# A change to a kernel

A Trainium2 kernel in raw Bass. Each change is traced through the code before it is run; then its result is given, and at the end why.

## The inputs

From the reference program:

~~~python
D_MODEL = 1024
BATCH = 1
SEQ = 256
DEPTH = 2
N_MIXERS = 2
N_CONV_LAYERS = (DEPTH + 1) // 2
N_MLA_LAYERS = DEPTH // 2
N_DENSE_LAYERS = (DEPTH + 1) // 2
N_MOE_LAYERS = DEPTH // 2
CONV_WIDTH = 3
N_HEADS = 8
QK_NOPE_DIM = 128
QK_ROPE_DIM = 64
QK_HEAD_DIM = QK_NOPE_DIM + QK_ROPE_DIM
V_HEAD_DIM = 128
Q_LORA_RANK = 384
KV_LORA_RANK = 256
ROPE_THETA = 10000.0
Q_BLOCK = 128
D_FF_DENSE = 2816
N_EXPERTS = 8
TOP_K = 2
D_FF_EXPERT = 2048
EPS = 1e-6
DEPTH_2 = 1
CHUNK = 64
MEM_LEN = 256
FOX_HEADS = 8
FOX_HEAD_DIM = 64
FOX_WIDTH = FOX_HEADS * FOX_HEAD_DIM
POOL_WIDTH = D_MODEL - FOX_WIDTH
POOL_WINDOWS = (2, 4, 8, 16)
POOL_GROUPS = len(POOL_WINDOWS)
POOL_GROUP_DIM = POOL_WIDTH // POOL_GROUPS
IN_COLS = 3 * FOX_WIDTH + POOL_WIDTH + FOX_HEADS
MEM_HEADS = 4
MEM_HEAD_DIM = 128
MEM_WIDTH = MEM_HEADS * MEM_HEAD_DIM
D_FF = ((-(-8 * D_MODEL // 3) + 255) // 256) * 256
_drawn_inputs = setup_inputs
def setup_inputs(seed=0):
    out = dict(first_inputs(seed))
    for name, value in second_inputs(seed + 1).items():
        if name != "x":
            out[name + "_2"] = value
    return out
def setup_inputs(seed=0):
    import zlib
    import numpy as np
    out = dict(_drawn_inputs(seed))
    spreads = {}
    factors = {'mla_q_a_norm': 8.0,
     'mla_kv_a_norm': 6.504,
     'mla_q_norm': 8.0,
     'mla_k_norm': 7.701,
     'g_q_fox_2': 6.218,
     'g_k_fox_2': 8.0,
     'g_mem_q_2': 8.0,
     'g_mem_kv_2': 8.0,
     'g_q_mem_2': 8.0,
     'g_k_mem_2': 8.0,
     'g_ffn_2': 8.0}
    for name, (base, spread) in spreads.items():
        noise = np.random.default_rng([zlib.crc32(name.encode()), seed]).standard_normal(out[name].shape)
        drawn = base * np.exp(spread * noise) if base else spread * noise
        out[name] = __import__('jax').numpy.asarray(drawn.astype(out[name].dtype))
    for name, factor in factors.items():
        out[name] = (out[name] * factor).astype(out[name].dtype)
    return out
~~~

## The kernel

This version passes the check below. Parts that the changes do not touch are left out, as marked.

~~~python
from contextlib import ExitStack
import concourse.bass as bass
import numpy as np
from concourse import mybir
P = 128
F32 = mybir.dt.float32
F32R = mybir.dt.float32r
I32 = mybir.dt.int32
ALU = mybir.AluOpType
ACT = mybir.ActivationFunctionType
AX = mybir.AxisListType
D = 1024
KD = D // P
T = 2
# ... lines 15 to 23 left out
AHEAD = 3
EXPERT_RING = RING + 2
HEADS, NOPE, ROPE = 8, 128, 64
QK = NOPE + ROPE
Q_RANK, KV_RANK = 384, 256
KQ, KKV = Q_RANK // P, KV_RANK // P
DOWN_COLS = Q_RANK + KV_RANK + ROPE
E = 8
FE = 2048
GU_CHUNKS = 2 * KD
QUARTERS = FE // HALF
EXPERT_CHUNKS = GU_CHUNKS + FE // (2 * P)
SLOT_ROWS = E * P
FOX_HEADS, FOX_DIM = 8, 64
FOX = FOX_HEADS * FOX_DIM
WINDOWS = (2, 4, 8, 16)
MEM_HEADS, MEM_DIM = 4, 128
MEM = MEM_HEADS * MEM_DIM
NEG = -1e30
TURNED_JOBS, PUT_JOBS, OVER_JOBS = 6, 5, 7
TURN_BANKS = (2, 3, 6, 7)
# ... lines 45 to 51 stand in the diff
SPLIT_BESIDE = (0, 2, 4)
C_IDENT, C_MASK, C_BEFORE, C_UPTO, C_ONES, C_IOTA, C_FREQ, C_TIE, C_ASIDE, C_SEL = np.cumsum(
    [0, P, P, P, P, P, P, ROPE // 2, E, 2 * T]).tolist()
C_END = C_SEL + FOX_HEADS * P
def shape_constants():
    c = np.zeros((P, C_END), np.float32)
    row, col = np.arange(P)[:, None], np.arange(P)[None, :]
    c[:, C_IDENT:C_IDENT + P] = row == col
    c[:, C_MASK:C_MASK + P] = np.where(col <= row, 0.0, NEG)
    c[:, C_BEFORE:C_BEFORE + P] = row < col
    c[:, C_UPTO:C_UPTO + P] = row <= col
    c[:, C_ONES:C_ONES + P] = 1.0
    c[:, C_IOTA:C_IOTA + P] = col
    c[:, C_FREQ:C_FREQ + ROPE // 2] = np.float32(10000.0) ** (
        -np.arange(0, ROPE, 2, dtype=np.float32) / np.float32(ROPE))
    c[:, C_TIE:C_TIE + E] = E - np.arange(E)
# ... lines 68 to 85 left out
def weight_stream(A):
    def rows(w, k0, kn, c0, n):
        return w[k0 * P:(k0 + kn) * P, c0:c0 + n].rearrange("(k p) n -> p k n", p=P)
    def tall(name, w, k, c0, n):
        step = min(k, CHUNK // n)
        return [(name, rows(w, k0, step, c0, n), step, n) for k0 in range(0, k, step)]
    def wide(name, w, k):
        return [(name, rows(w, k0, 2, 0, D), 2, D) for k0 in range(0, k, 2)]
    def ffn(tag, gate, gate_at, up, up_at, down):
        out = []
        for c0, n in FF_GROUPS:
            out += tall(tag + "_up", gate, KD, gate_at + c0, n) + tall(tag + "_up", up, KD, up_at + c0, n)
        return out + wide(tag + "_down", down, KF)
    first = []
    for half in range(2):
        for part in (1, 2, 0):
# ... lines 102 to 108 stand in the diff
        first.append(("mla_ukv", rows(A["mla_w_ukv"][0], 0, KKV, q * D, D), KKV, D))
    for q in range(UQ_GROUPS):
        first.append(("mla_uq", rows(A["mla_w_uq"][0], 0, KQ, q * 2 * QK, 2 * QK), KQ, 2 * QK))
    first += wide("mla_out", A["mla_w_o"][0], KD)
    last = []
    for q in range(4):
        last += tall("fox_in", A["w_in_2"][0], KD, q * HALF, HALF)
    for q in range(2):
        last += tall("mem_kv", A["w_mem_kv_2"][0], KD, q * HALF, HALF)
    last += wide("fox_out", A["w_out_2"][0], KD)
    last += tall("mem_q", A["w_mem_q_2"][0], KD, 0, HALF)
    last += wide("mem_out", A["w_mem_out_2"][0], MEM // P)
    gu = A["w_gate_up_2"][0]
    last += ffn("ffn2", gu, 0, gu, FF, A["w_down_2"][0])
    return first, last
def by_half(j):
# ... lines 125 to 136 left out
def build(nc, A, out, upto=None):
# ... lines 138 to 147 left out
    with ExitStack() as ctx:
        sems = {}
        def sem(name):
            if name not in sems:
                sems[name] = ctx.enter_context(nc.semaphore(name))
            return sems[name]
# ... lines 154 to 178 left out
        rope_g = sb("rope_g", [P, 2, ROPE])
        pos_i = sb("pos_i", [P, T], I32)
        pos_f = sb("pos_f", [P, T])
        cos2 = sb("cos2", [P, T, 2, ROPE // 2])
        sin = sb("sin", [P, T, ROPE // 2])
        nsin = sb("nsin", [P, T, ROPE // 2])
# ... lines 185 to 198 left out
        region(gain_rows=[P, P], conv_c=[P, T, HALF], conv_v=[P, T, HALF], conv_b=[P, T, HALF],
               conv_t=[P, S], conv_y=[P, 4, S],
               yT_hi=([P, KD, S], F32R), yT_lo=([P, KD, S], F32R), vT=[P, KD, S + 2],
               angle=[P, 2, T, ROPE // 2], turns=[P, T, ROPE // 2])
# ... lines 203 to 206 left out
        region(dn=[P, T, DOWN_COLS], q=[P, T, HEADS * QK], kv=[P, T, HEADS * 2 * P],
               rope=[P, T, 2 * HEADS, ROPE], tmp=[P, MLA_TMP], cT_hi=([P, KQ + KKV, S], F32R),
               cT_lo=([P, KQ + KKV, S], F32R), qkT=[P, 2, 2 * S], ropeQ=[P, 2, 2, S], ropeK=[P, 2, S],
               mla_st=[P, 2, 4, 2],
               rope_cos=[P, 2, T, ROPE], rope_sin=[P, 2, T, ROPE],
               k_bias=[P, T],
               c_ss=[P, 4], c_root=[P, 4], c_rinv=[P, 4], rope_ss=[P, T],
               q_scale=[P, 2, T, HEADS], qk_ss=[P, T, 2 * HEADS], qk_root=[P, T, 2 * HEADS], qk_rinv=[P, T, 2 * HEADS])
# ... lines 215 to 237 left out
        bank = [ctx.enter_context(nc.psum_tensor(f"bank{i}", [P, HALF], F32)) for i in range(8)]
        block = ctx.enter_context(nc.Block())
        class Stream:
            def __init__(self, tag, chunks):
                self.chunks = chunks
                self.landed = [sem(f"{tag}_landed{i}") for i in range(RING)]
                self.high, self.low, self.used = sem(tag + "_high"), sem(tag + "_low"), sem(tag + "_used")
            def size(self, i):
                return self.chunks[i][2] * self.chunks[i][3] if i < len(self.chunks) else CHUNK
        W1, W2 = Stream("w1", first), Stream("w2", last)
        def load(i, stream, view, k, n):
            slot = i % RING
            if i >= RING:
                nc.sync.wait_ge(stream.low, i - RING + 1)
            nc.sync.dma_start(raw[:, slot, :k * n].rearrange("p (k n) -> p k n", k=k), view)\
                .then_inc(stream.landed[slot], 16)
# ... lines 254 to 267 left out
        def raw_of(i, stream):
            if stream is W1 and i >= MOE0:
                return expert_raw[(i - MOE0) % EXPERT_RING]
            return raw[:, i % RING, :]
        def split_high(i, e, stream):
            slot, n = i % RING, stream.size(i)
            if stream is W1 and i >= MOE0:
# ... lines 275 to 277 left out
            else:
                nc.scalar.wait_ge(stream.landed[slot], 16 * (i // RING + 1))
            if i >= RING:
                nc.scalar.wait_ge(stream.used, i - RING + 1 + EXPERT_CHUNKS * e)
            nc.scalar.activation(w_hi[:, slot, :n], raw_of(i, stream)[:, :n], ACT.Copy).then_inc(stream.high, 1)
        def split_low(i, e, stream):
            slot, n = i % RING, stream.size(i)
            nc.vector.wait_ge(stream.high, i + 1 + EXPERT_CHUNKS * e)
            nc.vector.tensor_tensor(w_lo[:, slot, :n], raw_of(i, stream)[:, :n], w_hi[:, slot, :n].bitcast(F32),
                                    ALU.subtract).then_inc(stream.low, 1)
        norm_parts = ["conv", "ffn1", "mla", "moe", "fox", "memkv", "mem", "ffn2"]
        per_norm, ffns = {p: 1 for p in norm_parts}, {"ffn1": 1, "ffn2": 1}
        heads = {"mla": HEADS, "fox": FOX_HEADS, "mem": MEM_HEADS}
# ... lines 291 to 296 left out
        gives |= {n: (1, heads) for n in ("scores_in_psum", "scores_ready", "exps_done", "probs_ready", "pT_turned", "pT",
                                          "values_in_psum", "value_high", "value_low")}
# ... lines 299 to 302 left out
        class Splitter:
            def __init__(self, split, stream, end):
                self.split, self.stream, self.end, self.done = split, stream, end, 0
            def ahead(self, i):
                while self.done < min(i + AHEAD + 1, self.end):
                    self.split(self.done, 0, self.stream)
                    self.done += 1
        ENDS1 = MOE0 + AHEAD if "moe" in parts else min(MOE0, start_of.get({"conv": "ffn1_up", "ffn1": "mla_down"}.get(parts[-1], ""), MOE0))
# ... lines 311 to 327 left out
        def per_feature(c, n):
            return c.unsqueeze(len(c.shape)).broadcast_to(list(c.shape) + [n])
# ... lines 330 to 454 left out
        def _(act):
# ... lines 456 to 458 left out
            w1, w2 = Splitter(split_high, W1, ENDS1), Splitter(split_high, W2, ENDS2)
            def used(w, i):
                w.ahead(i)
                act.wait_ge(w.stream.used, i + 1)
# ... lines 463 to 467 left out
            def norm(p, src, ready, gname, hi, ss, rt, between=None):
                table(ACT.Sqrt)
                for b in range(4):
                    act.wait_ge(sem("xT_turned"), before(p, "xT_turned") + b + 1)
                    for j in range(2):
                        k = 2 * b + j
                        ins = A_(hi[:, k, :], bank[4 + b][:, j * S:(j + 1) * S], ACT.Copy, scale=g(gname, k))
# ... lines 475 to 485 left out
            def ffn(p, w):
# ... lines 487 to 490 left out
                def act_high(group):
                    nonlocal turned
                    for j in range(FF_GROUPS[group][1] // S):
                        act.wait_ge(sem("act_turned"), before(p, "act_turned") + turned + 1)
                        b = 4 + 2 * (group % 2) + j
                        A_(hi[:, 2 * turned:2 * turned + 2, :].rearrange("p k s -> p (k s)"), bank[b][:, :],
                           ACT.Copy).then_inc(sem("act_high"), 1)
                        turned += 1
                i = first_chunk
                for group, (_, n) in enumerate(FF_GROUPS):
                    parts_of = KD // (CHUNK // n) if CHUNK // n < KD else 1
                    used(w, i + parts_of - 1)
# ... lines 503 to 513 left out
            def attention(p, n_heads, blocks, scale, turn, value_part, filler=None, turned=0):
                st, p_, pT = M[p + "_st"], M[p + "_p"], M[p + "_pT"]
                width = blocks[-1][1]
                def exps(h):
                    act.wait_ge(sem("scores_ready"), before(p, "scores_ready") + h + 1)
                    if h >= 2:
                        act.wait_ge(sem("pT_turned"), before(p, "pT_turned") + h - 1)
                    for t, (a, b) in enumerate(blocks):
                        ins = A_(p_[:, h % 2, a:b], bank[SCORE_BANKS[p][h % 2]][:, a:b], ACT.Exp,
                                 bias=st[:, h % 2, 1, t:t + 1], scale=scale(t, h), accum_out=st[:, h % 2, 2, t:t + 1])
                    ins.then_inc(sem("exps_done"), 1)
                def copy_turned(h):
                    act.wait_ge(sem("pT_turned"), before(p, "pT_turned") + h + 1)
                    if h >= 2:
                        act.wait_ge(sem("values_in_psum"), before(p, "values_in_psum") + h - 1)
                    A_(pT[:, h % 2, :], bank[7][:, :width], ACT.Copy).then_inc(sem("pT"), 1)
                def value_high(h):
                    act.wait_ge(sem("values_in_psum"), before(p, "values_in_psum") + h + 1)
                    dst, src = value_part(h, xT_hi)
                    A_(dst, src, ACT.Copy).then_inc(sem("value_high"), 1)
                def filled(h):
# ... lines 535 to 541 stand in the diff
            act.wait_ge(sem("gains_turned"), 1)
            A_(gain[:, :KD], bank[0][:, :KD], ACT.Copy).then_inc(sem("gains_ready"), 1)
            act.wait_ge(sem("gains_ready"), 1)
            norm("conv", x, x_ready["conv"], GAIN_OF["conv"], xT_hi, sumsq, root, lambda: w1.ahead(1 - AHEAD))
            w1.ahead(0)
            act.wait_ge(sem("gains_turned"), 2)
            A_(gain[:, KD:], bank[7][:, KD:N_GAINS], ACT.Copy).then_inc(sem("gains_ready"), 1)
            act.wait_ge(sem("angles"), 1)
            for j in range(2):
                A_(cos2[:, :, j, :], angle[:, 1, :, :], ACT.Sin)
            A_(sin[:, :, :], angle[:, 0, :, :], ACT.Sin).then_inc(sem("rope_tables"), 1)
            act.wait_ge(sem("rope_tables"), 1)
            A_(nsin[:, :, :], sin[:, :, :], ACT.Copy, scale=-1.0).then_inc(sem("rope_tables"), 1)
            act.wait_ge(sem("gains_ready"), 2)
            act.wait_ge(sem("rinv"), before("conv", "rinv") + 1)
            def conv_gate(q, buf, name):
                used(w1, 2 * q + 1)
                for t in range(T):
                    ins = A_(buf[:, t, :], bank[2 * (q % 2) + t][:, :], ACT.Copy, scale=rinv[:, t:t + 1])
                ins.then_inc(sem(name), 1)
            def conv_v_turned(half):
                for j in range(2):
                    act.wait_ge(sem("conv_v_turned"), 2 * half + j + 1)
                    k = 4 * half + 2 * j
                    A_(M["vT"][:, k:k + 2, 2:], bank[4 + j][:, :].rearrange("p (k s) -> p k s", k=2),
                       ACT.Copy).then_inc(sem("conv_vT"), 1)
            def conv_high(half):
                act.wait_ge(sem("conv_y_done"), 4 * half + 4)
                A_(M["yT_hi"][:, 4 * half:4 * half + 4, :], M["conv_y"][:, :, :], ACT.Copy)\
# ... lines 571 to 576 left out
            w1.ahead(9)
# ... lines 578 to 580 left out
            conv_v_turned(1)
            conv_high(1)
            w1.ahead(start_of["conv_out"] + 3)
            if "ffn1" in parts:
                ffn("ffn1", w1)
            if "mla" in parts:
                dn, q, kv, tmp = M["dn"], M["q"], M["kv"], M["tmp"]
                norm("mla", x, x_ready["mla"], GAIN_OF["mla"], xT_hi, sumsq, root)
                act.wait_ge(sem("rinv"), before("mla", "rinv") + 1)
                i, n = start_of["mla_down"], DOWN_COLS // 2
                def latents_high(b):
                    act.wait_ge(sem("mla_c_turned"), b + 1)
                    for at_, k in enumerate(LATENTS[b]):
                        gk = g("q_a", k) if k < KQ else g("kv_a", k - KQ)
                        ins = A_(M["cT_hi"][:, k, :], bank[4 + b][:, at_ * S:(at_ + 1) * S], ACT.Copy, scale=gk)
                    ins.then_inc(sem("mla_c_high"), 1)
# ... lines 597 to 607 stand in the diff
                    for j, (a, b) in enumerate(((0, Q_RANK), (Q_RANK, Q_RANK + KV_RANK))):
                        ins = A_(junk[:, t, a:b], dn[:, t, a:b], ACT.Square, accum_out=M["c_ss"][:, 2 * j + t:2 * j + t + 1])
                    ins.then_inc(sem("mla_c_squares"), 1)
                act.wait_ge(sem("mla_c_squares"), T)
                A_(M["c_root"][:, 0:2], M["c_ss"][:, 0:2], ACT.Sqrt, bias=eps[:, :], scale=1.0 / Q_RANK)
                A_(M["c_root"][:, 2:4], M["c_ss"][:, 2:4], ACT.Sqrt, bias=eps[:, :], scale=1.0 / KV_RANK)\
                    .then_inc(sem("mla_c_root"), 1)
                for t in range(T):
                    ins = A_(junk[:, t, Q_RANK + KV_RANK:DOWN_COLS], dn[:, t, Q_RANK + KV_RANK:], ACT.Square,
                             accum_out=M["rope_ss"][:, t:t + 1])
                ins.then_inc(sem("mla_rope_squares"), 1)
                act.wait_ge(sem("mla_rope_squares"), 1)
                for pair in range(HEADS // 2):
                    w1.ahead(start_of["mla_ukv"] + pair // 2)
                    act.wait_ge(sem("mla_kv_done"), pair + 1)
                    for h in (2 * pair, 2 * pair + 1):
                        for t in range(T):
                            ins = A_(junk[:, t, h * NOPE:(h + 1) * NOPE], kv[:, t, h * 2 * P:h * 2 * P + NOPE],
                                     ACT.Square, accum_out=M["qk_ss"][:, t, HEADS + h:HEADS + h + 1])
                    ins.then_inc(sem("mla_k_squares"), 1)
                act.wait_ge(sem("mla_k_squares"), HEADS // 2)
                act.wait_ge(sem("mla_k_bias"), 1)
                for t in range(T):
                    ins = A_(M["qk_root"][:, t, HEADS:], M["qk_ss"][:, t, HEADS:], ACT.Sqrt, bias=M["k_bias"][:, t:t + 1],
                             scale=1.0 / QK)
                ins.then_inc(sem("mla_qk_root"), 1)
                w1.ahead(start_of["mla_uq"])
                def turn(h):
# ... lines 636 to 638 left out
                    A_(M["qkT"][:, h % 2, :S], bank[4][:, :S], ACT.Copy, scale=g("q_nope"))
                    A_(M["qkT"][:, h % 2, S:], bank[4][:, S:], ACT.Copy, scale=g("k_nope")).then_inc(sem("mla_qkT"), 1)
                in_junk = D // QK
                for pair in range(UQ_GROUPS):
                    act.wait_ge(W1.used, start_of["mla_uq"] + pair + 1)
                    for t in range(T):
                        ins = A_(q[:, t, pair * 2 * QK:(pair + 1) * 2 * QK], bank[2 * (pair % 2) + t][:, :2 * QK], ACT.Copy,
                                 scale=M["c_rinv"][:, t:t + 1])
                    ins.then_inc(sem("mla_q_done"), 1)
                    act.wait_ge(sem("mla_q_done"), pair + 1)
                    if pair == UQ_GROUPS - 1:
                        turn(0)
                    for h in (2 * pair, 2 * pair + 1):
                        for t in range(T):
                            at_ = HALF + ((h - in_junk) * T + t) * QK
                            dst = junk[:, t, h * QK:(h + 1) * QK] if h < in_junk else tmp[:, at_:at_ + QK]
                            ins = A_(dst, q[:, t, h * QK:(h + 1) * QK], ACT.Square,
                                     accum_out=M["qk_ss"][:, t, h:h + 1])
                    ins.then_inc(sem("mla_q_squares"), 1)
                act.wait_ge(sem("mla_q_squares"), UQ_GROUPS)
# ... lines 659 to 665 stand in the diff
            if "moe" in parts:
                h_, rt, rc = M["h"], M["rt"], M["rc"]
                act.wait_ge(sem("loaded_router"), 16)
                A_(router_hi[:, :, :], router[:, :, :], ACT.Copy).then_inc(sem("router_high"), 1)
                norm("moe", x, x_ready["moe"], GAIN_OF["moe"], xT_hi, sumsq, root)
                act.wait_ge(sem("moe_logits_ready"), 1)
                for t in range(T):
                    ins = A_(rt[:, 1, t, :], rt[:, 0, t, :], ACT.Exp, bias=rc[:, 0, t:t + 1],
                             accum_out=rc[:, 1, t:t + 1])
                ins.then_inc(sem("moe_exp"), 1)
                def job_high(number, b, dst):
                    act.wait_ge(sem("moe_job"), number + 1)
                    A_(dst.rearrange("p k s -> p (k s)"), bank[b][:, :], ACT.Copy).then_inc(sem("moe_job_high"), 1)
                def rows_high(number, b, half):
                    job_high(number, b, M["gT_hi"][:, 4 * half:4 * half + 4, :])
                def turn_high(number, quarter):
                    job_high(number, TURN_BANKS[quarter], M["eT_hi"][:, 4 * quarter:4 * quarter + 4, :])
                def silu(e, number, quarter):
                    act.wait_ge(W1.used, MOE0 + KD + EXPERT_CHUNKS * e)
                    act.wait_ge(sem("moe_job"), number)
                    A_(M["e_act"][:, quarter, :], bank[quarter][:, :], ACT.Silu).then_inc(sem("moe_silu_done"), 1)
                def expert(e):
                    number = first_job(e, TURNED_JOBS)
                    for c in range(EXPERT_CHUNKS):
                        split_high(MOE0 + c + AHEAD, e, W1)
# ... lines 691 to 703 left out
                    act.wait_ge(W1.used, MOE0 + EXPERT_CHUNKS + EXPERT_CHUNKS * e)
                    act.wait_ge(sem("moe_rows_stored"), 16 + 16 * e)
                    for half in range(2):
                        ins = A_(M["y"][:, half * HALF:(half + 1) * HALF], bank[half][:, :], ACT.Copy)
                    ins.then_inc(sem("moe_y"), 1)
                def expert_put(e, n, number, job, last):
                    for c in range(EXPERT_CHUNKS):
                        if c + AHEAD < EXPERT_CHUNKS:
                            split_high(MOE0 + c + AHEAD, e, W1)
# ... lines 713 to 717 left out
                        if c == 22:
                            act.wait_ge(W1.used, MOE0 + c + EXPERT_CHUNKS * e)
# ... lines 720 to 723 left out
                            A_(M["y"][:, :HALF], bank[0][:, :], ACT.Copy).then_inc(sem("moe_y"), 1)
                    act.wait_ge(W1.used, MOE0 + EXPERT_CHUNKS + EXPERT_CHUNKS * e)
                    A_(M["y"][:, HALF:], bank[1][:, :], ACT.Copy).then_inc(sem("moe_y"), 1)
                A_(M["y"][:, :], const[:, :D], ACT.Copy, scale=0.0).then_inc(sem("moe_y"), 1)
# ... lines 728 to 734 left out
                with act.If(over > 0):
                    with act.Fori(E, 2 * E) as e:
# ... lines 737 to 739 left out
                        for c in range(AHEAD):
                            split_high(MOE0 + c, e, W1)
                        expert_put(e, e - (E - 1), number, 3, False)
            if "fox" in parts:
                act.wait_ge(W1.used, MOE0 + E * EXPERT_CHUNKS + over * (E * EXPERT_CHUNKS))
                w2.ahead(-AHEAD)
                z, cs = M["z"], M["cs"]
                norm("fox", x, x_ready["fox"], GAIN_OF["fox"], xT_hi, sumsq, root, lambda: w2.ahead(1 - AHEAD))
                act.wait_ge(sem("loaded_forget"), 32)
                A_(forget_hi[:, :, :], forget_w[:, :, :], ACT.Copy).then_inc(sem("forget_high"), 1)
                act.wait_ge(sem("rinv"), before("fox", "rinv") + 1)
                for j in range(2):
                    used(w2, 2 * j + 1)
                    for t in range(T):
                        ins = A_(z[:, t, j * HALF:(j + 1) * HALF], bank[2 * j + t][:, :], ACT.Copy,
# ... lines 755 to 770 left out
                for k in range(FOX_HEADS // 2):
# ... lines 772 to 774 left out
                    for half in range(2):
                        rows_ = slice(FOX_DIM * half, FOX_DIM * (half + 1))
                        A_(M["fqT"][rows_, 2 * k + half, :], bank[4 + k % 2][rows_, :S], ACT.Copy,
                           scale=gain[rows_, GAIN_AT["g_q_fox"]:GAIN_AT["g_q_fox"] + 1])
                    A_(M["fkT"][:, k, :], bank[4 + k % 2][:, S:], ACT.Copy, scale=g("g_k_fox"))\
# ... lines 780 to 784 left out
                def beside(h):
                    if 1 <= h <= len(WINDOWS):
                        act.wait_ge(sem("pool_mapped"), h)
                        A_(xT_hi[:, KD // 2 + h - 1, :], bank[5][:, :S], ACT.Copy, scale=g("pool_scale", h - 1))\
                            .then_inc(sem("pool_high"), 1)
                    if h < len(WINDOWS):
# ... lines 791 to 793 left out
                        A_(M["mixed"][:, :], bank[4][:, :S], ACT.Copy).then_inc(sem("pool_mixed_copied"), 1)
                    if h in SPLIT_BESIDE:
                        w2.ahead(start_of["mem_kv"] + SPLIT_BESIDE.index(h))
                    if h == 5:
                        act.wait_ge(W2.used, start_of["mem_kv"] + 2)
                        for t in range(T):
                            ins = A_(M["mkv"][:, t, :MEM], bank[2 + t][:, :], ACT.Copy, scale=M["m_rinv"][:, t:t + 1])
# ... lines 801 to 811 left out
                def turned_pairs(dst, gname, signal, name):
                    for k in range(MEM_HEADS // 2):
                        act.wait_ge(sem(signal), k + 1)
                        A_(dst[:, 2 * k:2 * k + 2, :], bank[4 + k][:, :].rearrange("p (h s) -> p h s", h=2), ACT.Copy,
# ... lines 816 to 823 left out
            if "mem" in parts:
# ... lines 825 to 827 left out
                used(w2, start_of["mem_q"] + 1)
                for t in range(T):
                    ins = A_(mq[:, t, :], bank[t][:, :], ACT.Copy, scale=rinv[:, t:t + 1])
# ... lines 831 to 842 left out
        def _(dve):
# ... lines 844 to 850 left out
            w1, w2 = Splitter(split_low, W1, ENDS1), Splitter(split_low, W2, ENDS2)
            def used(w, i):
                w.ahead(i)
                dve.wait_ge(w.stream.used, i + 1)
# ... lines 855 to 871 left out
            def residual(p, w, last_chunk, halves_apart=False):
                if not halves_apart:
                    w.ahead(last_chunk)
                for half in range(2):
# ... lines 876 to 879 left out
                    else:
                        dve.wait_ge(w.stream.used, last_chunk + 1)
# ... lines 882 to 885 left out
            def ffn(p, w):
# ... lines 887 to 889 left out
                def act_low(group):
                    nonlocal turned
                    for j in range(FF_GROUPS[group][1] // S):
                        dve.wait_ge(sem("act_high"), before(p, "act_high") + turned + 1)
                        b = 4 + 2 * (group % 2) + j
                        pair = slice(2 * turned, 2 * turned + 2)
                        V.tensor_tensor(lo[:, pair, :].rearrange("p k s -> p (k s)"), bank[b][:, :],
                                        hi[:, pair, :].bitcast(F32).rearrange("p k s -> p (k s)"),
# ... lines 898 to 900 left out
                for group, (_, n) in enumerate(FF_GROUPS):
# ... lines 902 to 906 left out
                    used(w, i - 1)
# ... lines 908 to 915 left out
            def attention(p, n_heads, blocks, opposite, turn, value_part, filler=None, turned=0):
# ... lines 917 to 930 left out
                def value_low(h):
                    dve.wait_ge(sem("value_high"), before(p, "value_high") + h + 1)
# ... lines 933 to 935 left out
                def filled(h):
                    if filler:
                        filler(h)
                for i in range(-2, n_heads + 1):
                    for stage, h in ((probabilities, i), (turn, i + 2), (scores, i + 1), (value_low, i - 1),
                                     (filled, i)):
                        if 0 <= h < n_heads and not (stage is turn and h < turned):
                            stage(h)
# ... lines 944 to 947 left out
            norm("conv", lambda: w1.ahead(1 - AHEAD))
            w1.ahead(0)
# ... lines 950 to 954 left out
            freq = const[:, C_FREQ:C_FREQ + ROPE // 2]
# ... lines 956 to 973 left out
            def conv_v(half):
                used(w1, 6 * half + 3)
# ... lines 976 to 1002 left out
            w1.ahead(8)
            conv_taps(0)
            conv_v(1)
            w1.ahead(11)
            conv_taps(1)
            residual("conv", w1, start_of["conv_out"] + 3)
            if "ffn1" in parts:
                ffn("ffn1", w1)
            if "mla" in parts:
                dn, q, kv, tmp, rp = M["dn"], M["q"], M["kv"], M["tmp"], M["rope"]
                norm("mla")
                w1.ahead(start_of["mla_down"] + 1)
                n2, cosT, sinT = ROPE // 2, M["rope_cos"], M["rope_sin"]
                V.memset(M["mla_st"][:, :, :, :], 0.0)
                for half in range(2):
                    V.memset(M["ropeQ"][ROPE * (1 - half):ROPE * (2 - half), :, half, :], 0.0)
# ... lines 1019 to 1026 left out
                w1.ahead(start_of["mla_down"] + 3)
                for b in range(3):
                    dve.wait_ge(sem("mla_c_high"), b + 1)
                    for at_, k in enumerate(LATENTS[b]):
                        gk = g("q_a", k) if k < KQ else g("kv_a", k - KQ)
                        ins = V.scalar_tensor_tensor(M["cT_lo"][:, k, :], bank[4 + b][:, at_ * S:(at_ + 1) * S],
                                                     gk, M["cT_hi"][:, k, :].bitcast(F32), ALU.mult, ALU.subtract)
                    ins.then_inc(sem("mla_c_low"), 1)
                inverse("mla_c_root", "mla_c_rinv", 1, M["c_rinv"][:, :], M["c_root"][:, :])
                dve.wait_ge(sem("mla_dn"), 2)
                dn_rope = dn[:, :, Q_RANK + KV_RANK:]
                kt, kr = (tmp[:, a:a + T * ROPE].rearrange("p (t d) -> p t d", t=T)
                          for a in (MLA_TMP - 2 * T * ROPE, MLA_TMP - T * ROPE))
                V.tensor_tensor(kr[:, :, :], dn_rope, cosT[:, 1, :, :], ALU.mult)
                V.tensor_tensor(kt[:, :, :n2], dn_rope[:, :, n2:], sinT[:, 1, :, :n2], ALU.mult)
                link(V.tensor_tensor(kt[:, :, n2:], dn_rope[:, :, :n2], sinT[:, 1, :, n2:], ALU.mult))
                V.tensor_tensor(kr[:, :, :], kr[:, :, :], kt[:, :, :], ALU.add)
                dve.wait_ge(sem("mla_rope_squares"), 1)
                V.tensor_scalar(M["k_bias"][:, :], M["rope_ss"][:, :], 1.0 / QK, EPS, ALU.mult, ALU.add)\
                    .then_inc(sem("mla_k_bias"), 1)
# ... lines 1047 to 1060 stand in the diff
                    heads_ = slice(2 * pair, 2 * pair + 2)
                    turned_ = tmp[:, pair % 2 * S:(pair % 2 + 1) * S].rearrange("p (t h d) -> p t h d", t=T, h=2)
                    for t in range(T):
                        qr = q[:, t, :].rearrange("p (h d) -> p h d", h=HEADS)[:, heads_, NOPE:]
                        def over_heads(v):
                            return v.unsqueeze(1).broadcast_to([P, 2, v.shape[-1]])
                        V.tensor_tensor(turned_[:, t, :, :n2], qr[:, :, n2:], over_heads(sinT[:, 0, t, :n2]), ALU.mult)
                        V.tensor_tensor(turned_[:, t, :, n2:], qr[:, :, :n2], over_heads(sinT[:, 0, t, n2:]), ALU.mult)
# ... lines 1069 to 1088 stand in the diff
                    dve.wait_ge(sem("mla_rope_turned"), h // 2 + 1)
                    if h >= 4:
                        dve.wait_ge(sem("scores_in_psum"), before("mla", "scores_in_psum") + h - 2)
                    buf = h // 2 % 2
                    for half in range(2):
                        rows_ = slice(ROPE * half, ROPE * (half + 1))
                        V.tensor_copy(M["ropeQ"][rows_, buf, half, :], bank[5][rows_, :S])
                    V.tensor_copy(M["ropeK"][:, buf, :], bank[5][:, S:]).then_inc(sem("mla_ropeT"), 1)
                rotate_queries(2)
                turn(0)
                rotate_queries(3)
                inverse("mla_qk_root", "mla_qk_rinv", 2, M["qk_rinv"][:, :, :HEADS], M["qk_root"][:, :, :HEADS])
                V.tensor_scalar(M["q_scale"][:, 0, :, :], M["qk_rinv"][:, :, :HEADS], QK ** -0.5, None, ALU.mult)
                link(V.tensor_scalar(M["q_scale"][:, 1, :, :], M["qk_rinv"][:, :, :HEADS], -(QK ** -0.5), None, ALU.mult))
# ... lines 1103 to 1109 stand in the diff
            if "moe" in parts:
                rt, rc, slot_of, gate_of = M["rt"], M["rc"], M["slot_of"], M["gate_of"]
                dve.wait_ge(sem("router_high"), 1)
                V.tensor_tensor(router_lo[:, :, :], router[:, :, :], router_hi[:, :, :].bitcast(F32), ALU.subtract)\
                    .then_inc(sem("router_low"), 1)
                def copy_product():
                    dve.wait_ge(sem("moe_product"), 1)
                    V.tensor_copy(M["logitsT"][:, :], bank[0][:E, :S]).then_inc(sem("moe_product_copied"), 1)
                norm("moe", copy_product)
                def normed(t):
                    V.scalar_tensor_tensor(M["h"][:, t, :], x[:, t, :], rinv[:, t:t + 1], M["moe_g"][:, :],
                                           ALU.mult, ALU.mult).then_inc(sem("moe_h"), 1)
                dve.wait_ge(sem("moe_logits"), 1)
                L = [rt[:, j, :, :] for j in range(20)]
                R = [rc[:, j, :] for j in range(8)]
# ... lines 1125 to 1137 left out
                ties = const[:, C_TIE:C_TIE + E].unsqueeze(1).broadcast_to([P, T, E])
# ... lines 1139 to 1169 left out
                def rows_of_choices():
                    per_expert = iota[:, :E].unsqueeze(1).broadcast_to([P, T, E])
# ... lines 1172 to 1202 left out
                def expert_act(e, quarter):
# ... lines 1204 to 1206 left out
                    else:
                        dve.wait_ge(W1.used, MOE0 + GU_CHUNKS + EXPERT_CHUNKS * e)
                    V.tensor_tensor(M["e_act"][:, quarter, :], bank[4 + quarter][:, :], M["e_act"][:, quarter, :],
                                    ALU.mult).then_inc(sem("moe_act_done"), 1)
                def expert(e):
                    n_high = first_job(e, TURNED_JOBS)
                    for c in range(EXPERT_CHUNKS):
                        if c == 14:
                            expert_act(e, 0)
                        split_low(MOE0 + c + AHEAD, e, W1)
# ... lines 1217 to 1241 left out
                def expert_put(e, n, number, job, n_high, last):
                    for c in range(EXPERT_CHUNKS):
                        if c == 14:
                            expert_act(e, 0)
                        if c + AHEAD < EXPERT_CHUNKS:
                            split_low(MOE0 + c + AHEAD, e, W1)
# ... lines 1248 to 1265 left out
                w1.ahead(MOE0)
# ... lines 1267 to 1277 left out
                with dve.If(over > 0):
                    with dve.Fori(E, 2 * E) as e:
# ... lines 1280 to 1286 left out
                        for c in range(AHEAD):
# ... lines 1288 to 1293 left out
            if "fox" in parts:
                z, cs = M["z"], M["cs"]
                w2.ahead(-AHEAD)
                norm("fox", lambda: w2.ahead(1 - AHEAD))
# ... lines 1298 to 1327 left out
                def fox_group(j):
                    used(w2, 2 * j + 1)
# ... lines 1330 to 1356 left out
                dve.wait_ge(W2.used, start_of["mem_kv"] + 4)
# ... lines 1358 to 1388 left out
        def _(pe):
# ... lines 1390 to 1398 left out
            def tall(w, i, e, xh, xl, k0, kn, n, banks, start, stop, tokens=T, turned_for=None):
# ... lines 1400 to 1408 left out
                ins.then_inc(w.used, 1)
            def wide(w, i, e, xh, xl, k0, banks, start, stop, tokens=T, halves_signal=None):
# ... lines 1411 to 1420 left out
                ins.then_inc(w.used, 1)
# ... lines 1422 to 1450 left out
            def out_rest(p, w, chunks, n_heads):
# ... lines 1452 to 1456 left out
                for c in range(chunks):
                    out_half(w, start_of[p + "_out"] + c, 2 * c, 1, c == 0, c == chunks - 1).then_inc(w.used, 1)
# ... lines 1459 to 1497 left out
            def attention(p, n_heads, blocks, turn, score, value, filler=None):
# ... lines 1499 to 1512 left out
                def filled(h):
                    if filler:
                        filler(h)
                for i in range(-2, n_heads + 1):
                    for stage, h in ((turn, i + 2), (scores, i + 1), (filled, i), (values, i - 1), (probabilities, i)):
                        if 0 <= h < n_heads:
                            stage(h)
# ... lines 1520 to 1533 left out
            for q_ in range(6):
                if bank_free[q_]:
                    pe.wait_ge(sem(bank_free[q_][0]), bank_free[q_][1])
                pair = (2 * (q_ % 2), 2 * (q_ % 2) + 1)
                group(W1, 2 * q_, xT_hi, xT_lo, HALF, pair, "conv" if q_ == 0 else None)
# ... lines 1539 to 1556 left out
            if "ffn1" in parts:
                ffn("ffn1", W1)
            if "mla" in parts:
                dn, q, kv = M["dn"], M["q"], M["kv"]
                norm("mla", x, x_ready["mla"])
                n = DOWN_COLS // 2
                def turn_latents(b):
                    for at_, k in enumerate(LATENTS[b]):
                        for t in range(T):
                            ins = turn_(bank[4 + b][:, (at_ * T + t) * P:(at_ * T + t + 1) * P],
                                        dn[:, t, k * P:(k + 1) * P], ident)
                    ins.then_inc(sem("mla_c_turned"), 1)
                for j in range(2):
                    for c in range(2):
                        tall(W1, start_of["mla_down"] + 2 * j + c, 0, xT_hi, xT_lo, 4 * c, 4, n, (2 * j, 2 * j + 1),
                             c == 0, c == 1, turned_for="mla")
# ... lines 1573 to 1586 stand in the diff
                            cols = slice(k * D + s * HALF, k * D + (s + 1) * HALF)
                            for t in range(T):
                                tok = slice(t * P, (t + 1) * P)
                                ins = three(bank[2 * s + t][:, :], cth[:, KQ + k, tok], ctl[:, KQ + k, tok],
                                            wh[:, cols], wl[:, cols], k == 0, k == KKV - 1)
                        ins.then_inc(W1.used if s else sem("mla_kv_first"), 1)
                free = [("mla_kv_done", 3), ("mla_kv_done", 4), ("mla_q_done", 1), ("mla_q_done", 2)]
                pe.wait_ge(sem("mla_c_low"), 3)
                for j in range(UQ_GROUPS):
                    pe.wait_ge(sem(free[j][0]), free[j][1])
                    tall(W1, start_of["mla_uq"] + j, 0, cth, ctl, 0, KQ, 2 * QK, (2 * (j % 2), 2 * (j % 2) + 1), True, True)
                def turn(h):
                    pe.wait_ge(sem("mla_heads_ready"), max(h // 2, 1))
                    if h:
                        pe.wait_ge(sem("mla_qkT"), h)
# ... lines 1602 to 1605 left out
                    if h % 2 == 0:
                        if h:
                            pe.wait_ge(sem("mla_ropeT"), h // 2)
                        for j in range(2):
                            for t in range(T):
                                pair = M["rope"][:, t, j * HEADS + h:j * HEADS + h + 2, :]
                                ins = turn_(bank[5][:, (j * T + t) * P:(j * T + t + 1) * P],
                                            pair.rearrange("p h d -> p (h d)"), ident)
# ... lines 1614 to 1635 left out
                attention("mla", HEADS, CAUSAL, turn, score, value, out_beside("mla", W1))
                out_rest("mla", W1, KD // 2, HEADS)
            if "moe" in parts:
# ... lines 1639 to 1685 left out
                def up(e, together):
                    for k in range(KD - 2):
# ... lines 1688 to 1690 left out
                        ins.then_inc(W1.used, 1)
                    last_two = [(k, weights(W1, MOE0 + KD + k, e)) for k in (KD - 2, KD - 1)]
                    for quarter in range(QUARTERS):
                        for k, (wh, wl) in last_two:
                            ins = product(4 + quarter, k, wh, wl, quarter)
                            if quarter == QUARTERS - 1:
                                ins.then_inc(W1.used, 1)
# ... lines 1698 to 1702 left out
                def expert(e, first):
                    number = first_job(e, TURNED_JOBS)
                    pe.wait_ge(sem("moe_drained"), number)
                    for k in range(KD):
# ... lines 1707 to 1711 left out
                        ins.then_inc(W1.used, 1)
# ... lines 1713 to 1728 left out
                def expert_put(e, n, number, job, last):
                    pe.wait_ge(sem("moe_y"), E + 2 * n)
                    for k in range(KD):
# ... lines 1732 to 1734 left out
                        ins.then_inc(W1.used, 1)
# ... lines 1736 to 1781 left out
            if "fox" in parts:
# ... lines 1783 to 1828 left out
                def memory_product(quarter):
# ... lines 1830 to 1842 left out
                    if half:
                        ins.then_inc(W2.used, 1)
# ... lines 1845 to 1940 left out
~~~

## The check

Each version is built for the chip and then run in the instruction-level simulator with its race detector on. The run must end, and the outputs must be finite and agree with the reference within bounds. A version can fail by a data race, a semaphore race, a deadlock, NaN or inf, wrong values, a read of memory that it has not written, or a refusal by the build. The simulator fills memory that was never written with NaN and refuses most reads of bytes that still belong to an earlier tile.

## Change 1, to the kernel above

~~~diff
--- before.py
+++ after.py
@@ -45,7 +45,7 @@
 GATHER_JOBS = 2
 FIRST_PUT = GATHER_JOBS + TURNED_JOBS * (E - 1)
 FIRST_OVER = FIRST_PUT + PUT_JOBS
-LATENTS = ((0, 1), (3, 4), (2,))
+LATENTS = ((3, 4), (0, 1), (2,))
 UQ_GROUPS = HEADS // 2
 SCORE_BANKS = {"mla": (6, 3), "fox": (6, 1), "mem": (6, 3)}
 MLA_TMP = 5 * 3 * P
@@ -102,7 +102,7 @@
             first += tall("conv_in", A["conv_w_in"][0], KD, part * D + half * HALF, HALF)
     first += wide("conv_out", A["conv_w_out"][0], KD)
     first += ffn("ffn1", A["ffn_w_gate"][0], 0, A["ffn_w_up"][0], 0, A["ffn_w_down"][0])
-    for q in range(2):
+    for q in (1, 0):
         w, n = A["mla_w_down"][0], DOWN_COLS // 2
         first += [("mla_down", rows(w, k0, 4, q * n, n), 4, n) for k0 in (0, 4)]
     for q in range(2):
@@ -535,7 +535,7 @@
                     if filler:
                         filler(h)
                 for i in range(-2, n_heads + 1):
-                    for stage, h in ((turn, i + 2), (copy_turned, i), (value_high, i - 1), (filled, i), (exps, i + 1)):
+                    for stage, h in ((turn, i + 2), (copy_turned, i), (value_high, i - 1), (exps, i + 1), (filled, i)):
                         if 0 <= h < n_heads and not (stage is turn and h < turned):
                             stage(h)
             act.wait_ge(sem("zeroed"), 2)
@@ -597,11 +597,11 @@
                 for j in range(2):
                     used(w1, i + 2 * j + 1)
                     for t in range(T):
-                        ins = A_(dn[:, t, j * n:(j + 1) * n], bank[2 * j + t][:, :n], ACT.Copy,
+                        ins = A_(dn[:, t, (1 - j) * n:(2 - j) * n], bank[2 * j + t][:, :n], ACT.Copy,
                                  scale=rinv[:, t:t + 1])
                     ins.then_inc(sem("mla_dn"), 1)
+                    latents_high(j)
                     w1.ahead(i + 3)
-                    latents_high(j)
                 latents_high(2)
                 act.wait_ge(sem("mla_dn"), 2)
                 for t in range(T):
@@ -659,7 +659,8 @@
                 A_(M["qk_root"][:, :, :HEADS], M["qk_ss"][:, :, :HEADS], ACT.Sqrt, bias=eps[:, :], scale=1.0 / QK)\
                     .then_inc(sem("mla_qk_root"), 1)
                 def split_out(h):
-                    w1.ahead(start_of["mla_out"] + h // 2 - AHEAD)
+                    if h in (1, 3, 5, 6):
+                        w1.ahead(start_of["mla_out"] + h // 2 - AHEAD)
                 attention("mla", HEADS, [(0, P), (P, 3 * P)], lambda t, h: M["q_scale"][:, 0, t, h:h + 1], turn,
                           lambda h, o: (o[:, h, :], bank[1][:, :S]), split_out, 1)
                 w1.ahead(start_of["mla_out"] + 3)
@@ -1047,14 +1048,16 @@
                 for c in range(2):
                     for s in range(2):
                         if s == 0:
-                            w1.ahead(start_of["mla_ukv"] + c)
+                            if c == 0:
+                                w1.ahead(start_of["mla_ukv"])
                             dve.wait_ge(sem("mla_kv_first"), c + 1)
                         else:
-                            used(w1, start_of["mla_ukv"] + c)
+                            dve.wait_ge(w1.stream.used, start_of["mla_ukv"] + c + 1)
                         for t in range(T):
                             ins = V.tensor_scalar(kv[:, t, c * D + s * HALF:c * D + (s + 1) * HALF],
                                                   bank[2 * s + t][:, :], M["c_rinv"][:, 2 + t:3 + t], None, ALU.mult)
                         ins.then_inc(sem("mla_kv_done"), 1)
+                w1.ahead(start_of["mla_ukv"] + 1)
                 w1.ahead(start_of["mla_uq"])
                 def rotate_queries(pair):
                     dve.wait_ge(sem("mla_q_done"), pair + 1)
@@ -1069,20 +1072,19 @@
                         ins = V.tensor_tensor(rp[:, t, heads_, :], qr, over_heads(cosT[:, 0, t, :]), ALU.mult)
                     link(ins)
                     ins = V.tensor_tensor(rp[:, :, heads_, :], rp[:, :, heads_, :], turned_, ALU.add)
-                    if pair >= 2:
+                    if pair >= 1:
                         ins.then_inc(sem("mla_heads_ready"), 1)
                 def scale_keys(t):
                     rk = M["qk_rinv"][:, t, HEADS:]
                     kh = kv[:, t, :].rearrange("p (h d) -> p h d", h=HEADS)
                     V.tensor_tensor(kh[:, :, :NOPE], kh[:, :, :NOPE], per_feature(rk, NOPE), ALU.mult)
-                    ins = V.tensor_tensor(rp[:, t, HEADS:, :], kr[:, t, :].unsqueeze(1).broadcast_to([P, HEADS, ROPE]),
+                    V.tensor_tensor(rp[:, t, HEADS:, :], kr[:, t, :].unsqueeze(1).broadcast_to([P, HEADS, ROPE]),
                                     per_feature(rk, ROPE), ALU.mult)
-                    if t == T - 1:
-                        ins.then_inc(sem("mla_heads_ready"), 1)
                 inverse("mla_qk_root", "mla_qk_rinv", 1, M["qk_rinv"][:, :, HEADS:], M["qk_root"][:, :, HEADS:])
                 for t in range(T):
-                    rotate_queries(t)
                     scale_keys(t)
+                rotate_queries(0)
+                rotate_queries(1)
                 def turn(h):
                     if h % 2:
                         return
@@ -1103,7 +1105,8 @@
                 def opposite(h, to, best):
                     return V.tensor_tensor(to, best, M["q_scale"][:, 1, :, h], ALU.mult)
                 def split_out(h):
-                    w1.ahead(start_of["mla_out"] + h // 2 - AHEAD)
+                    if h in (2, 4, 6, 7):
+                        w1.ahead(start_of["mla_out"] + (h - 1) // 2 - AHEAD)
                 attention("mla", HEADS, [(0, P), (P, 3 * P)], opposite, turn,
                           lambda h, o: (o[:, h, :], bank[1][:, :S]), split_out, 1)
                 residual("mla", w1, start_of["mla_out"] + 3, True)
@@ -1573,14 +1576,15 @@
                         if (j, c) == (1, 0):
                             pe.wait_ge(sem("mla_dn"), 1)
                             turn_latents(0)
-                pe.wait_ge(sem("mla_dn"), 2)
-                turn_latents(1)
-                turn_latents(2)
                 cth, ctl = M["cT_hi"], M["cT_lo"]
-                pe.wait_ge(sem("mla_c_low"), 2)
+                pe.wait_ge(sem("mla_c_low"), 1)
                 for c in range(2):
                     wh, wl = weights(W1, start_of["mla_ukv"] + c, 0)
                     for s in range(2):
+                        if (c, s) == (0, 1):
+                            pe.wait_ge(sem("mla_dn"), 2)
+                            turn_latents(1)
+                            turn_latents(2)
                         if c:
                             pe.wait_ge(sem("mla_kv_done"), s + 1)
                         for k in range(KKV):
~~~

### Trace

1. The hunks in order.
- `LATENTS` becomes ((3,4),(0,1),(2,)): latents per turn, banks 4, 5, 6.
- The `mla_down` stream order becomes q = 1, then 0: column halves of 352.
- ACT attention: `exps(i+1)` now precedes `filled(i)` (mla, fox, mem).
- ACT dn copy: columns `(1-j)*n`; `latents_high(j)` moves ahead of `w1.ahead(i + 3)`.
- ACT `split_out`: only h = 1, 3, 5, 6.
- DVE kv loop: fewer `ahead` calls, a plain wait on `used`, and `ahead(ukv+1)` after the loop.
- DVE: `mla_heads_ready` is raised by rotation pair 1 instead of `scale_keys(1)`; both key scalings run before both rotations.
- DVE `split_out`: h = 2, 4, 6, 7 with `(h - 1) // 2`.
- PE: ukv (0,0) starts at `mla_c_low` 1; latents 1 and 2 are turned before (0,1).

2. Columns. DOWN_COLS = 384+256+64 = 704, so n = 352. The first two chunks now carry columns 352..703. PE puts j=0 in banks 0,1, and ACT writes `dn[:, t, 352:704]` for j=0 and 0:352 for j=1. This matches the stream order. Is latent group 0 complete at `mla_dn` 1? Blocks 3 and 4 are columns 384..639, inside the half that landed. Block 2 is 256..383 and straddles both halves; it is turned after `mla_dn` 2. The rope columns 640..703 and the squares are read behind `dve.wait_ge(sem("mla_dn"), 2)` and `act.wait_ge(sem("mla_dn"), 2)`. Values are right.

3. ukv at `mla_c_low` 1. It reads `cth[:, KQ + k, tok]` for k = 0,1, which are latents 3 and 4. DVE's b=0 trip writes `cT_lo` for these after `mla_c_high` 1, so both hi and lo exist. The c_low 3 wait still stands before uq reads latents 0..2.

4. PSUM for that part. ukv (0,0) writes banks 0,1. Their last reader is the ACT copy j=0, and PE waited for `mla_dn` 1 at (j,c)=(1,0). Before (0,1) writes banks 2,3, `mla_dn` 2 is waited. Turns 1 and 2 fill banks 5 and 6, whose norm data was consumed before the down products could finish. While ACT or DVE reads bank 4, PE is on 0, 1, 5, 6. The (0,0) accumulation closes at `k == KKV - 1` before the turns, and they use other banks. No collision.

5. Is there a cycle in the down section? Let i be the first down chunk. RING is in left-out lines; a lookahead of 3 fits a ring of 4, taken as the tightest case.
ACT `used(w1, i+1)` has split through i+4. It copies j=0 and waits for turned 1. PE needs chunk i+2, whose high is issued and whose low DVE makes in `ahead(mla_down+1)`, so turn 0 happens. ACT then does `ahead(i+3)`; high i+6 needs used ≥ i+3, and chunk i+2 is already consumed. PE uses i+3, ACT copies j=1 and raises `mla_dn` 2.
DVE passes `ahead(mla_down+3)`, then c_low 1. PE runs (0,0) with low i+4, sees `mla_dn` 2, turns groups 1 and 2. ACT then copies groups 1 and 2 high, and DVE reaches c_low 3. No edge goes back.

6. The kv loop. ukv is i+4, i+5. DVE's `ahead(ukv)` needs high i+7; ACT issues it in pair 0 before waiting for `mla_kv_done` 1, with used ≥ i+4 already met. For c=0, s=1 DVE waits used ≥ ukv+1, the same number `used` gave. For c=1 PE needs low i+5, already made. PE waits kv_done 1 then 2, and DVE gives 3 and 4. After the loop DVE waits for high i+8 and i+9. ACT issues i+8 at pair 2 and i+9 in `ahead(uq)`, after the root. The root needs `mla_k_bias`, which DVE raised before the loop. The uq banks keep their kv_done 3 and 4 waits. Closed.

7. Key scaling and rotations. `scale_keys(0)` reads `qk_rinv` directly after `inverse`. Is that a same-engine stale read? The body of `inverse` is left out. The unchanged query-side call is likewise followed at once by a `tensor_scalar` of its result, but what it waits for is not printed; its semaphore name and count arguments fit a wait there. `kr` was written before the k_bias increment, and the ACT root then comes back through `mla_qk_root`, so it is ordered.

8. `mla_heads_ready` counts. Old: 1 after `scale_keys(1)`, then pairs 2 and 3 give 2 and 3. New: pairs 1, 2, 3 give 1, 2, 3. PE waits max(h//2,1): head 0 and head 2 need 1, head 4 needs 2, head 6 needs 3. Turn 2 takes pair 1, the very instruction that increments. The keys were scaled earlier on DVE, whose queue is strict FIFO by the Trainium skill's PSUM page; besides, `link(ins)` in the rotations lies between them and the increment. `q` for pairs 0 and 1 is covered because DVE waited `mla_q_done` 2.
The `tmp` slots: pair 0 uses 0..255, pair 1 uses 256..511, pair 2 reuses the first with all of pair 1 between. ACT's `tmp` squares occupy 512..1663 and kt/kr 1664..1919. Disjoint.

9. Out chunks. ACT highs: h=1 → `ahead(out-3)` gives chunk 0; h=3 gives 1; h=5 gives 2; h=6 gives 3. DVE lows: h=2, 4, 6, 7 give chunks 0, 1, 2, 3. `residual(..., True)` does not split before its left half, so all four must come here: they do. Each low follows its high by at least one head.
Could PE's filler want a chunk sooner? Its lines are left out. Chunk c reads heads 2c and 2c+1, and PE makes `values(2c+1)` in trip 2c+2 after `filled`, so the filler cannot take the whole chunk before h = 2c+3. Lows at DVE trips 2, 4, 6 precede PE trips 3, 5, 7, and chunk 3 falls to `out_rest`. DVE trip 2 needs PE only up to `probabilities(2)` in trip 2. A per-head filler at h=2 would cycle, but the printed `out_half(w, start + c, 2 * c, ...)` starts at a whole chunk's first head.

10. `exps` before `filled` for every attention. ACT `exps(i+1)` needs PE `scores(i+1)` and DVE `scores(i+1)`, both placed before those engines' `filled(i)`, and pT_turned from PE trip i-1. Any filler of trip i-1 was issued by ACT already. ACT `copy_turned(i)` already waits on PE's `probabilities(i)`, which follows PE's `filled(i)`, so PE's `filled(i)` cannot need ACT's `filled(i)`. No cycle. Could some engine have leaned on `exps_done` to imply a filler copy finished? The visible fillers raise their own signals (`pool_high`, `pool_mixed_copied`, stream.high); some bodies are left out.

11. Weighing. No fault follows from the printed lines. The riskiest new access is ukv reading latents 3 and 4 after only `mla_c_low` 1, closed by `LATENTS[0] = (3, 4)` together with the swapped down halves. Remaining doubt lies in the unseen filler for the out products, where a cycle would be a hang. The forecast is a pass.

Verdict before the run: it passes the check (chance of passing: 88 in 100).

### Result

The version passed the check. It also gave the right result on a Trainium2 chip.

## Why change 1 passed

A near version failed with a data race:

~~~text
RaceCondition: Single-core race (core 0)
READ(rope) without proper synchronization with prior op WRITE(rope) which is DVE instruction #213, but this READ is only synchronized with DVE instructions through #210.
Prior Instruction I-2713 : DVE TensorTensor out=[dt.float32@rope_set:[[2048, 128], [1, 128]]] in=[dt.float32@q_set+128:[[3072, 128], [192, 2], [1, 64]], dt.float32@rope_cos_set:[[256, 128], [0, 2], [1, 64]]] op=AluOpType.mult 
[cut]
~~~

From that version to this one (the hunks that bear on the fault; 3 others are left out):

~~~diff
--- before.py
+++ after.py
@@ -1072,5 +1073,5 @@
                     link(ins)
                     ins = V.tensor_tensor(rp[:, :, heads_, :], rp[:, :, heads_, :], turned_, ALU.add)
-                    if pair >= 2:
+                    if pair >= 1:
                         ins.then_inc(sem("mla_heads_ready"), 1)
                 def scale_keys(t):
@@ -1078,8 +1079,6 @@
                     kh = kv[:, t, :].rearrange("p (h d) -> p h d", h=HEADS)
                     V.tensor_tensor(kh[:, :, :NOPE], kh[:, :, :NOPE], per_feature(rk, NOPE), ALU.mult)
-                    ins = V.tensor_tensor(rp[:, t, HEADS:, :], kr[:, t, :].unsqueeze(1).broadcast_to([P, HEADS, ROPE]),
+                    V.tensor_tensor(rp[:, t, HEADS:, :], kr[:, t, :].unsqueeze(1).broadcast_to([P, HEADS, ROPE]),
                                     per_feature(rk, ROPE), ALU.mult)
-                    if t == T - 1:
-                        ins.then_inc(sem("mla_heads_ready"), 1)
                 inverse("mla_qk_root", "mla_qk_rinv", 1, M["qk_rinv"][:, :, HEADS:], M["qk_root"][:, :, HEADS:])
                 for t in range(T):
~~~

The easiest place to break was the `mla_heads_ready` count once both key scalings run before both rotations. PE's `turn(h)` waits for `max(h // 2, 1)`, so heads 0 and 2 go at count 1 and read `rope` for query pairs 0 and 1 and for the keys.

Here `if pair >= 1:` puts the first increment on the final add of `rotate_queries(1)`, which follows `scale_keys(0)`, `scale_keys(1)` and `rotate_queries(0)` on DVE. Pairs 2 and 3 then give 2 and 3, which heads 4 and 6 wait for.

The near version kept `if t == T - 1: ins.then_inc(...)` in `scale_keys` and `if pair >= 2:`. With the scalings moved first, count 1 came before either rotation. Its message fits: a READ of `rope`, synchronised with DVE only through #210, meets a WRITE that is DVE #213. The named instruction is I-2713, a multiply of `q_set+128` by `rope_cos_set` into `rope_set`, in form the `over_heads(cosT[:, 0, t, :])` product. Three multiplies per token make #213 the third after #210, so likely pair 0, t = 0. The reader is not named; PE's turn of head 0 is likely. The rule, that a read is covered only up to the counted instruction, comes from the message.

The trace in hindsight. The forecast was right. Step 8 decided it: it placed the increment after both scalings and both rotations and counted 1, 2, 3 against PE's 1, 1, 2, 3.

A false sentence: step 4, "While ACT or DVE reads bank 4, PE is on 0, 1, 5, 6". After `turn_latents(0)` PE goes on to the last down chunk, in banks 2 and 3, and it starts ukv (0,0) and the later turns only after `mla_c_low` 1, which DVE raises once both ACT and DVE have read bank 4. During those reads PE is therefore on banks 2 and 3 or waiting, and the conclusion that there is no collision still holds.

Steps 5, 7, 9 and 10 rested on left-out lines: the ring size, `inverse`, the PE filler and other fillers. The pass settles the doubts about a cycle in the out chunks and a missing order behind `exps`.

To carry over. When producers on one engine are reordered, check that the increment a consumer counts sits on the last of the writes it reads or on a later compute instruction of that engine, and recount each consumer's wait value against the new increments.
